# Earlier start of the first two output tiles: h-block slot assignment, order of the last gate projections, and the lead-in to the output loop

A Trainium2 kernel in Tile, reviewed for correctness before it was run.

## The reference

~~~python
import jax, jax.numpy as jnp
from jax import lax
import numpy as np
D_MODEL = 1024
BATCH = 1
SEQ = 256
DEPTH = 1
DEC_BATCH = 1
DEC_SEQ = 2048
PAST_LEN = 512
GRID_W = 64
EXPAND = 2
D_MIX = EXPAND * D_MODEL
D_SSD = D_MIX // 2
D_CONF = D_MIX - D_SSD
SSD_HEAD_DIM = 64
SSD_HEADS = D_SSD // SSD_HEAD_DIM
SSD_GROUPS = 2
HEADS_PER_GROUP = SSD_HEADS // SSD_GROUPS
D_STATE = 128
SSD_CONV_W = 5
SSD_CONV_CH = D_SSD + 2 * SSD_GROUPS * D_STATE
CHUNK = 128
N_DIR = 2
CONF_CONV_W = 31
EPS = 1e-6
I_Z = D_SSD
I_XBC = I_Z + SSD_CONV_CH
I_DT = I_XBC + N_DIR * SSD_HEADS
I_GA = I_DT + D_CONF
I_GB = I_GA + D_CONF
IN_COLS = I_GB + D_CONF
kernel_name = "hybrid_ssd_conformer_diffusion_step"
def rms_norm(x, g):
    xf = x.astype(jnp.float32)
    y = xf * lax.rsqrt(jnp.mean(xf * xf, axis=-1, keepdims=True) + EPS)
    return (y * g.astype(jnp.float32)).astype(x.dtype)
def layer_norm(x, g, b):
    xf = x.astype(jnp.float32)
    mu = jnp.mean(xf, axis=-1, keepdims=True)
    var = jnp.mean(jnp.square(xf - mu), axis=-1, keepdims=True)
    y = (xf - mu) * lax.rsqrt(var + EPS)
    return (y * g.astype(jnp.float32) + b.astype(jnp.float32)).astype(x.dtype)
def depthwise_conv(x, w, b):
    k, ch = w.shape
    out = lax.conv_general_dilated(
        x, w.reshape(k, 1, 1, ch).astype(x.dtype), window_strides=(1, 1),
        padding=((k // 2, k // 2), (0, 0)),
        dimension_numbers=('NHWC', 'HWIO', 'NHWC'), feature_group_count=ch)
    return out + b.astype(x.dtype)
def segsum(a):
    t = a.shape[-1]
    idx = jnp.arange(t)
    xr = jnp.where(idx[:, None] > idx[None, :], a[..., :, None], 0.0)
    s = jnp.cumsum(xr, axis=-2)
    return jnp.where(idx[:, None] >= idx[None, :], s, -jnp.inf)
def ssd_scan(x, dt, a, b_in, c_in, h0):
    bsz, seqlen = x.shape[:2]
    nc = seqlen // CHUNK
    g, r, p, n = SSD_GROUPS, HEADS_PER_GROUP, SSD_HEAD_DIM, D_STATE
    xg = (x * dt[..., None]).reshape(bsz, nc, CHUNK, g, r, p)
    la = (dt * a).reshape(bsz, nc, CHUNK, g, r).transpose(0, 3, 4, 1, 2)
    bc = b_in.reshape(bsz, nc, CHUNK, g, n)
    cc = c_in.reshape(bsz, nc, CHUNK, g, n)
    la_cum = jnp.cumsum(la, axis=-1)
    decay_in = jnp.exp(segsum(la))
    cb = jnp.einsum('bclgn,bcsgn->bgcls', cc, bc)
    y_diag = jnp.einsum('bgcls,bgrcls,bcsgrp->bclgrp', cb, decay_in, xg)
    decay_to_end = jnp.exp(la_cum[..., -1:] - la_cum)
    states = jnp.einsum('bclgn,bgrcl,bclgrp->bcgrpn', bc, decay_to_end, xg)
    h0g = h0.astype(jnp.float32).reshape(bsz, 1, g, r, p, n)
    states = jnp.concatenate([h0g, states], axis=1)
    chunk_tot = jnp.pad(la_cum[..., -1], ((0, 0), (0, 0), (0, 0), (1, 0)))
    decay_chunk = jnp.exp(segsum(chunk_tot))
    states = jnp.einsum('bgrzc,bcgrpn->bzgrpn', decay_chunk, states)
    prev, final = states[:, :-1], states[:, -1]
    y_off = jnp.einsum('bclgn,bcgrpn,bgrcl->bclgrp', cc, prev, jnp.exp(la_cum))
    y = (y_diag + y_off).reshape(bsz, seqlen, SSD_HEADS, p)
    return y, final.reshape(bsz, SSD_HEADS, p, n)
def ssd_branch(z, xbc, dt_raw, conv_w, conv_b, a_log, dt_bias, d_skip, norm_g, h0):
    bsz, seqlen, _ = xbc.shape
    xbc = jax.nn.silu(depthwise_conv(xbc[:, :, None, :], conv_w, conv_b)[:, :, 0, :])
    xs, b_in, c_in = jnp.split(xbc.astype(jnp.float32), [D_SSD, D_SSD + SSD_GROUPS * D_STATE], axis=-1)
    xs = xs.reshape(bsz, seqlen, SSD_HEADS, SSD_HEAD_DIM)
    b_in = b_in.reshape(bsz, seqlen, SSD_GROUPS, D_STATE)
    c_in = c_in.reshape(bsz, seqlen, SSD_GROUPS, D_STATE)
    dt = jax.nn.softplus(dt_raw.astype(jnp.float32).reshape(bsz, seqlen, N_DIR, SSD_HEADS)
                         + dt_bias.astype(jnp.float32))
    a = -jnp.exp(a_log.astype(jnp.float32))
    y_f, h_f = ssd_scan(xs, dt[:, :, 0], a[0], b_in, c_in, h0[:, 0])
    y_b, h_b = ssd_scan(jnp.flip(xs, 1), jnp.flip(dt[:, :, 1], 1), a[1],
                        jnp.flip(b_in, 1), jnp.flip(c_in, 1), h0[:, 1])
    y = y_f + jnp.flip(y_b, 1) + d_skip.astype(jnp.float32)[:, None] * xs
    y = y.reshape(bsz, seqlen, D_SSD) * jax.nn.silu(z.astype(jnp.float32))
    y = rms_norm(y, norm_g)
    return y.astype(z.dtype), jnp.stack([h_f, h_b], axis=1)
def conformer_branch(ga, gb, conv_w, conv_b, ln_g, ln_b):
    h = ga * jax.nn.sigmoid(gb)
    h = depthwise_conv(h, conv_w, conv_b)
    h = layer_norm(h, ln_g, ln_b)
    return jax.nn.silu(h)
def trunk_layer(x, mod, grid, h0, g_pre, g_post, w_in, ssd_conv_w, ssd_conv_b, a_log, dt_bias,
                d_skip, ssd_norm_g, conf_conv_w, conf_conv_b, conf_ln_g, conf_ln_b, w_out):
    bsz, seqlen, _ = x.shape
    shift, scale, gate = jnp.split(mod[:, None, :].astype(x.dtype), 3, axis=-1)
    h = rms_norm(x, g_pre) * (1 + scale) + shift
    u = h @ w_in
    z, xbc, dt_raw, ga, gb, gsil = jnp.split(u, [I_Z, I_XBC, I_DT, I_GA, I_GB], axis=-1)
    y_ssd, h_fin = ssd_branch(z, xbc, dt_raw, ssd_conv_w, ssd_conv_b, a_log, dt_bias, d_skip,
                              ssd_norm_g, h0)
    rows, cols = grid
    y_conf = conformer_branch(ga.reshape(bsz, rows, cols, D_CONF), gb.reshape(bsz, rows, cols, D_CONF),
                              conf_conv_w, conf_conv_b, conf_ln_g, conf_ln_b)
    y_conf = y_conf.reshape(bsz, seqlen, D_CONF) * jax.nn.silu(gsil)
    out = jnp.concatenate([y_ssd.astype(x.dtype), y_conf.astype(x.dtype)], axis=-1) @ w_out
    return x + gate * rms_norm(out, g_post), h_fin
def setup_inputs(seed: int = 0) -> dict:
    key = jax.random.key(seed)
    ks = jax.random.split(key, 24)
    f32 = jnp.float32
    nrm = lambda k, shape, s: jax.random.normal(k, shape, f32) * s
    dt0 = jnp.exp(jax.random.uniform(ks[12], (DEPTH, N_DIR, SSD_HEADS), f32,
                                     np.log(1e-3).astype(np.float32), np.log(1e-1).astype(np.float32)))
    return {
        "x_prompt": nrm(ks[0], (BATCH, SEQ, D_MODEL), 1.0),
        "x_sample": nrm(ks[1], (DEC_BATCH, DEC_SEQ, D_MODEL), 1.0),
        "state_ssd": nrm(ks[2], (DEC_BATCH, DEPTH, N_DIR, SSD_HEADS, SSD_HEAD_DIM, D_STATE), 0.1),
        "c": nrm(ks[3], (DEC_BATCH, D_MODEL), 1.0),
        "c_ctx": nrm(ks[4], (D_MODEL,), 1.0),
        "w_mod": nrm(ks[5], (DEPTH, D_MODEL, 3 * D_MODEL), 0.2 * D_MODEL ** -0.5),
        "b_mod": nrm(ks[6], (DEPTH, 3 * D_MODEL), 0.02),
        "g_pre": 1.0 + nrm(ks[7], (DEPTH, D_MODEL), 0.1),
        "g_post": 1.0 + nrm(ks[8], (DEPTH, D_MODEL), 0.1),
        "w_in": nrm(ks[9], (DEPTH, D_MODEL, IN_COLS), D_MODEL ** -0.5),
        "ssd_conv_w": nrm(ks[10], (DEPTH, SSD_CONV_W, SSD_CONV_CH), SSD_CONV_W ** -0.5),
        "ssd_conv_b": nrm(ks[11], (DEPTH, SSD_CONV_CH), 0.01),
        "ssd_a_log": jnp.log(jax.random.uniform(ks[13], (DEPTH, N_DIR, SSD_HEADS), f32, 1.0, 16.0)),
        "ssd_dt_bias": dt0 + jnp.log(-jnp.expm1(-dt0)),
        "ssd_d": 1.0 + nrm(ks[14], (DEPTH, SSD_HEADS), 0.1),
        "ssd_norm_g": 1.0 + nrm(ks[15], (DEPTH, D_SSD), 0.1),
        "conf_conv_w": nrm(ks[16], (DEPTH, CONF_CONV_W, D_CONF), CONF_CONV_W ** -0.5),
        "conf_conv_b": nrm(ks[17], (DEPTH, D_CONF), 0.01),
        "conf_ln_g": 1.0 + nrm(ks[18], (DEPTH, D_CONF), 0.1),
        "conf_ln_b": nrm(ks[19], (DEPTH, D_CONF), 0.01),
        "w_out": nrm(ks[20], (DEPTH, D_MIX, D_MODEL), D_MIX ** -0.5),
    }
def reference(x_prompt, x_sample, state_ssd, c, c_ctx, w_mod, b_mod, g_pre, g_post, w_in,
              ssd_conv_w, ssd_conv_b, ssd_a_log, ssd_dt_bias, ssd_d, ssd_norm_g,
              conf_conv_w, conf_conv_b, conf_ln_g, conf_ln_b, w_out):
    ctx_b, ctx_len = x_prompt.shape[0], x_prompt.shape[1]
    rows = x_sample.shape[1] // GRID_W
    ctx_grid = (ctx_len, 1)
    lat_grid = (rows, GRID_W)
    silu_ctx = jax.nn.silu(c_ctx)[None, :]
    silu_c = jax.nn.silu(c)
    h0_ctx = jnp.zeros((ctx_b, N_DIR, SSD_HEADS, SSD_HEAD_DIM, D_STATE), jnp.float32)
    xp, xs = x_prompt, x_sample
    ctx_states = []
    for l in range(DEPTH):
        lp = (g_pre[l], g_post[l], w_in[l], ssd_conv_w[l], ssd_conv_b[l], ssd_a_log[l], ssd_dt_bias[l],
              ssd_d[l], ssd_norm_g[l], conf_conv_w[l], conf_conv_b[l], conf_ln_g[l], conf_ln_b[l], w_out[l])
        mod_ctx = silu_ctx @ w_mod[l] + b_mod[l]
        xp, st = trunk_layer(xp, mod_ctx, ctx_grid, h0_ctx, *lp)
        ctx_states.append(st.astype(x_prompt.dtype))
        mod_lat = silu_c @ w_mod[l] + b_mod[l]
        xs, _ = trunk_layer(xs, mod_lat, lat_grid, state_ssd[:, l], *lp)
    new_state_ssd = jnp.stack(ctx_states, axis=1)
    return (xp, xs, new_state_ssd)
_drawn_inputs = setup_inputs
def setup_inputs(seed=0):
    import zlib
    import numpy as np
    out = dict(_drawn_inputs(seed))
    spreads = {}
    factors = {'state_ssd': 8.0,
     'g_post': 5.111,
     'ssd_conv_b': 3.146,
     'ssd_d': 7.882,
     'ssd_norm_g': 5.106,
     'conf_conv_b': 8.0,
     'conf_ln_g': 8.0,
     'conf_ln_b': 64.0}
    for name, (base, spread) in spreads.items():
        noise = np.random.default_rng([zlib.crc32(name.encode()), seed]).standard_normal(out[name].shape)
        drawn = base * np.exp(spread * noise) if base else spread * noise
        out[name] = __import__('jax').numpy.asarray(drawn.astype(out[name].dtype))
    for name, factor in factors.items():
        out[name] = (out[name] * factor).astype(out[name].dtype)
    return out
~~~

## The kernel before

This version passed the check below.

Parts that the change does not touch are left out, as marked.

~~~python
from contextlib import ExitStack
import concourse.bass as bass
import concourse.tile as tile
from concourse import mybir
from concourse.masks import make_identity
from concourse._compat import with_exitstack
F32 = mybir.dt.float32
F32R = mybir.dt.float32r
BF16 = mybir.dt.bfloat16
AF = mybir.ActivationFunctionType
ALU = mybir.AluOpType
MUL, ADD, SUB, MAX, MIN = ALU.mult, ALU.add, ALU.subtract, ALU.max, ALU.min
PSUM = bass.MemoryType.PSUM
DRAM = bass.MemoryType.DRAM
P = 128
D = 1024
KT = D // P
NH = 16
HD = 64
NT = 18
NCTX = 2
LAT = 2048
EPS = 1e-6
HT = (10, 8)
TOK = (0, 256, 768, 1280, 1792)
BNS = (256, 512, 512, 512, 512)
ORDER = ((1, 2, 0), (3, 4))
SLOT = (0, 1, 2, 1, 2)
RAWO = (2, 260, 772, 130, 642)
NF = 3
PREP = 16
Z0, XBC0, DT0, GA0, GB0, GS0 = 0, 1024, 2560, 2592, 3616, 4640
WCOL = [c + j * 128 for c, n in ((XBC0, 12), (GA0, 8), (GB0, 8), (Z0, 8), (GS0, 8)) for j in range(n)]
NCT = 12
N1 = 1280
N2 = 1152
CW = 31
C_CONVW, C_CONVB, C_GPRE, C_NORMG, C_LNG, C_LNB = 0, 60, 72, 80, 88, 96
C_CONFW, C_CONFB, C_C, C_BSH, C_BSC = 104, 352, 360, 376, 384
NCOL = 392
NEG = -1.0e30
LN_FLOOR = 2.0611536181902037e-09
def merge(a, na, b, nb):
    steps, x, y = [], 0, 0
    for _ in range(na + nb):
        if y * na >= x * nb and x < na or y >= nb:
            steps.append(a)
            x += 1
        else:
            steps.append(b)
            y += 1
    return steps
def take(gen, n):
    for _ in range(n):
        yield next(gen, None)
class InOrder:
    def __init__(self, tc, eng):
        self._tc, self._eng, self.on = tc, eng, False
    def __getattr__(self, name):
        f = getattr(self._eng, name)
        if not self.on:
            return f
        return lambda *a, **k: self._tc.keep_in_program_order(f(*a, **k))
@with_exitstack
def backbone_kernel(ctx, tc, xa, xt_in, cols, rows, wconv, conf_b, gp_row, bg_row, state0, w_mod, w_dt, w_in, w_out,
                    y_ctx, y_lat, new_state):
    nc = tc.nc
    G, DMA = nc.gpsimd, nc.sync
    V, S, T = (InOrder(tc, e) for e in (nc.vector, nc.scalar, nc.tensor))
    const = ctx.enter_context(tc.tile_pool(name="const", bufs=1))
    psp = ctx.enter_context(tc.tile_pool(name="psum", bufs=1, space=PSUM))
    drp = ctx.enter_context(tc.tile_pool(name="dram", bufs=1, space=DRAM))
    def bank(tag, name):
        return psp.tile([P, 512], F32, tag=tag, name=name, bufs=3 if tag == "mm" else 5)
    def dram(name, shape):
        return drp.tile(shape, F32, tag=name, name=name)
    XB = [dram(f"xb{h}", [NCT * P, n]) for h, n in ((0, N1), (1, N2))]
    HALO = dram("halo", [NCT, P, 130])
    ZS = [dram(f"zs{h}", [D, HT[h] * P]) for h in range(2)]
    GL = [dram(f"gl{j}", [P, NT * P]) for j in range(KT)]
    GS = [dram(f"gs{h}", [D, HT[h] * P]) for h in range(2)]
    CV = dram("cv", [D, NT * P])
    YP = [dram(f"yp{i}", [P, D]) for i in range(NT)]
    ST = [dram(f"st{i}", [P, D]) for i in range(NT)]
    LT = [dram(f"lt{h}", [HT[h] * 32, P]) for h in range(2)]
    EL = [dram(f"el{h}", [HT[h] * 32, P]) for h in range(2)]
    GGD = dram("ggd", [2, D])
    WHD = [dram(f"whd{t}", [P, D]) for t in range(len(WCOL))]
    WLD = [dram(f"wld{t}", [P, D]) for t in range(len(WCOL))]
    def xb_slice(i, c0, n):
        h = 0 if i < 9 else 1
        off = i * P if i < 2 else (258 + (i - 2) * P if i < 9 else (i - 9) * P)
        return XB[h][c0 * P:(c0 + n) * P, off:off + P].rearrange("(c p) t -> p c t", p=P)
    def place(i):
        return (0, i) if i < HT[0] else (1, i - HT[0])
    def chan_slice(buf, i):
        h, il = place(i)
        return buf[h][:, il * P:(il + 1) * P].rearrange("(c p) t -> p c t", p=P)
    gaps = iter(range(9))
    def gap(pool, n):
        pool.tile([P, n // 4], F32, name=f"gap{next(gaps)}")
    gap(const, 96)
    ident = const.tile([P, P], F32, name="ident")
    make_identity(nc, ident)
    cv = const.tile([P, NCOL], F32, name="cv")
    DMA.dma_start(cv, cols)
    nhalf = const.tile([P, 1], F32, name="nhalf")
    G.memset(nhalf, -0.5)
    ones = const.tile([P, P], F32, name="ones")
    G.memset(ones, 1.0)
    eTb = const.tile([P, NT, NH], F32, name="eTb")
    S1 = const.tile([P, 2, KT], F32, name="S1")
    SH = const.tile([P, 2, KT], F32, name="SH")
    b3 = lambda t: t.rearrange("p (h c) -> p h c", c=HD)
    bh = lambda t: t.unsqueeze(2).to_broadcast([P, 8, HD])
    def rstd_of(pool, ms, name):
        r = pool.tile([P, 1], F32, tag="rstd", name=name, bufs=4)
# ... lines 118 to 142 left out
    wp = ph_h.enter_context(tc.tile_pool(name="wp", bufs=1, side="right"))
    evp = ph_h.enter_context(tc.tile_pool(name="evp", bufs=1, side="right"))
    ph_b = [ExitStack() for _ in range(3)]
    hps = [None] * 3
    for b in (2, 1, 0):
        hps[b] = ph_b[b].enter_context(tc.tile_pool(name=f"hp{b}", bufs=1, side="right"))
    ph_a = ExitStack()
    pa = ph_a.enter_context(tc.tile_pool(name="pa", bufs=1))
    ph_c = ExitStack()
    cp = ph_c.enter_context(tc.tile_pool(name="cp", bufs=1, side="right"))
    def ev(name):
        return evp.tile([P, 512], F32, tag="ev", name=name, bufs=3)
    def big(name):
        return cp.tile([P, D], F32, tag="x4", name=name, bufs=3)
    def slab(name):
        return cp.tile([P, 1284], F32, tag="c5", name=name, bufs=5)
    sc = pa.tile([P, 2, 8], F32, name="sc")
    rw = pa.tile([P, 64], F32, name="rw")
    dcol = pa.tile([P, 8], F32, name="dcol")
    nega = pa.tile([P, 32], F32, name="nega")
    cwh = pa.tile([P, 72], F32, name="cwh")
    V.tensor_scalar(cwh, cv[:, 0:72], 0.5, None, MUL)
    cfb2 = pa.tile([P, 8], F32, name="cfb2")
    V.tensor_scalar(cfb2, cv[:, C_CONFB:C_CONFB + 8], 2.0, None, MUL)
    wdr = pa.tile([P, KT, 32], F32, name="wdr")
    eTf = pa.tile([P, NT, NH], F32, name="eTf")
    gap(pa, 32)
    wdt = pa.tile([P, KT * 64 + 64], F32R, name="wdt")
    G.memset(wdt[:, KT * 64:].bitcast(F32), 0.0)
    DT = pa.tile([P, HT[0], 32], F32, name="DT")
    WB = pa.tile([P, NT, 32], F32, name="WB")
    WS = pa.tile([P, NT, 32], F32, name="WS")
    Sf = [pa.tile([P, 512], F32, name=f"Sf{g}") for g in range(2)]
# ... lines 176 to 180 left out
    def load_x(b):
        for i in range(TOK[b] // P, (TOK[b] + BNS[b]) // P):
            xin[i] = cp.tile([P, D], F32, tag="x4", name=f"xin{i}", bufs=3)
            DMA.dma_start(xin[i], xa[i * P:(i + 1) * P, :])
    def modulation(h):
        mp = bank("mm", f"mp{h}")
        for k in range(KT):
            if h == 1 and k in (4, 5):
                wm = None
                if k == 4:
                    wm = pa.tile([P, 2, 512], F32, tag="xT", name=f"wm{h}_{k}", bufs=1)
            elif h == 1 and k > 5:
                wm = cp.tile([P, 2, 512], F32, tag="x4", name=f"wm{h}_{k}", bufs=3)
            else:
                w = 2 if h else 4
                if k % w == 0:
                    wms = hps[0 if h else 2].tile([P, w, 2, 512], F32, tag="ab"[k // w], name=f"wm{h}_{k}")
                wm = wms[:, k % w]
            src = w_mod[k * P:(k + 1) * P, 0:2 * D].rearrange("p (s c) -> p s c", s=2)[:, :, h * 512:(h + 1) * 512]
            if wm is None:
                wm = [pa.tile([P, 512], F32, tag=f"el{e}", name=f"wm{h}_{k}{e}", bufs=1) for e in range(2)]
# ... lines 202 to 224 left out
    def hprep(b, out):
        o, BN = TOK[b], BNS[b]
        nt = BN // P
        hh = hps[SLOT[b]].tile([P, KT, BN], F32R, tag="a", name=f"hh{b}")
        hl = hps[SLOT[b]].tile([P, KT, BN], F32R, tag="b", name=f"hl{b}")
        out[b] = (hh, hl)
        a = 1 if b == 0 else 0
        rs = []
        ts = {}
        def load_t(k):
            ts[k] = pa.tile([P, 512], F32, tag=f"lb{k % 2}", name=f"ht{b}_{k}", bufs=4)[:, :BN]
# ... lines 236 to 246 left out
        for t in range(nt):
            i = o // P + t
            ms = evp.tile([P, 1], F32, tag="ms", name=f"ms{i}", bufs=4)
            if b == 1:
                V.tensor_scalar(ms, pms[t][:, 0:1], 1.0 / D, EPS, MUL, ADD)
            else:
                xt = xin.pop(i)
                S.activation(xt, xt, AF.Square, accum_out=ms)
                V.tensor_scalar(ms, ms, 1.0 / D, EPS, MUL, ADD)
            rs.append(rstd_of(evp, ms, f"xr{i}"))
        yield
        pr = bank("ss", f"pr{b}")
        for t in range(nt):
            T.matmul(pr[:, t * P:(t + 1) * P], rs[t].to_broadcast([P, P]), ident, start=True, stop=True)
        def split(k):
            t = ts.pop(k)
            S.copy(hh[:, k, :], t)
            V.tensor_tensor(hl[:, k, :], t, hh[:, k, :].bitcast(F32), SUB)
        for k in range(KT):
# ... lines 266 to 269 left out
            S.activation(t, t, AF.Identity, bias=SH[:, a, k:k + 1], scale=S1[:, a, k:k + 1])
            if k > 0 and not (b == 1 and k == 4):
                split(k - 1)
            if b == 1 and k == 3:
                split(k)
            yield
        split(KT - 1)
        yield
    def dt_block(b, hb):
        o, BN = TOK[b], BNS[b]
        nt = BN // P
        hh, hl = hb[b]
        pd = bank("ss", f"pd{b}")
        for k in range(KT):
# ... lines 284 to 299 left out
    def load_w(half, c0):
        t = WCOL.index(c0)
        wl = wp.tile([P, KT, P], F32R, tag="wl", name=f"wl{c0}_{half}", bufs=3)
        wh = wp.tile([P, KT, P], F32R, tag="wh", name=f"wh{c0}_{half}", bufs=3)
# ... lines 304 to 308 left out
        for u in range(2):
            ks = slice(4 * u, 4 * u + 4)
            wr = wp.tile([P, 4, P], F32, tag="wr", name=f"wr{c0}_{u}", bufs=2)
# ... lines 312 to 318 left out
    for half in range(2):
        cs = [XBC0 + ct * P for ct in range(NCT)]
        for j in range(8):
            cs += [GB0 + j * P, GA0 + j * P]
        cs += [Z0 + j * P for j in range(8)] + [GS0 + j * P for j in range(8)]
        wcols += [(half, c) for c in cs]
    wq = []
    def next_w():
        while len(wq) < 3 and wcols:
            wq.append(load_w(*wcols.pop(0)))
        return wq.pop(0)
    def mm_cm(ps, w, h):
        wh, wl = w
        hh, hl = h
        BN = hh.shape[2]
# ... lines 334 to 338 left out
    def dt_post(half):
        n = HT[half]
        sl = slice(half * HT[0], half * HT[0] + n)
        tb = pa.tile([P, D], F32, tag="xT", name=f"dtb{half}", bufs=1)
        dt = pa.tile([P, 512], F32, tag="yo", name=f"dtv{half}", bufs=1)[:, 0:n * 32].rearrange("p (i h) -> p i h", h=32)
# ... lines 344 to 372 left out
        tri = pa.tile([P, 512], F32, tag="sb", name=f"tri{half}", bufs=1)[:, 0:2 * P].rearrange("p (d l) -> p d l", d=2)
# ... lines 374 to 402 left out
        yield
    def xbc_unit(half, ct, hb, tails):
        w = next_w()
        raw = slab(f"raw{half}_{ct}")
# ... lines 407 to 412 left out
        for b in ORDER[half]:
            ps = bank("mm", f"xp{half}_{ct}_{b}")
            yield from mm_cm(ps, w, hb[b])
            S.copy(raw[:, RAWO[b]:RAWO[b] + BNS[b]], ps[:, 0:BNS[b]])
        tails.append(conv5(half, ct, raw))
    def conv5(half, ct, raw):
# ... lines 419 to 432 left out
        yield
    def xbc_phase(half, first, hb, prep, tails, dtp):
        def tail_step():
            if tails and next(tails[0], 0) == 0:
                tails.pop(0)
                if tails:
# ... lines 439 to 441 left out
        for b in range(nb):
            s = 0
            dts.append(dt_block(ORDER[half][b], hb))
            for u in first:
                for _ in range(8):
                    s += 1
                    if half == 0 and b == 0 and u is not first[-1]:
                        continue
                    next(u)
                    if b < nb - 1 and s * PREP // (8 * NF) > (s - 1) * PREP // (8 * NF):
                        next(prep[b], None)
                    if s > 10 and s % 2 and dts:
                        next(dts[0], None)
            if b < nb - 1:
# ... lines 456 to 463 left out
        m = 0
        for _ in chain(xbc_unit(half, ct, hb, tails) for ct in range(NF, NCT)):
            m += 1
            if m % (5, 3)[half] == 0:
# ... lines 468 to 475 left out
    gl_done = set()
    def gab_unit(half, j, hb):
        wb = next_w()
        wa = next_w()
        gl_done.discard(j)
        for b in ORDER[half]:
            BN, o = BNS[b], TOK[b]
            pg = bank("mm", f"gb{half}_{j}_{b}")
            yield from mm_cm(pg, wb, hb[b])
            th = ev(f"gth{half}_{j}_{b}")[:, :BN]
            S.activation(th, pg[:, :BN], AF.Tanh, scale=0.5)
            pa_ = bank("mm", f"ga{half}_{j}_{b}")
            yield from mm_cm(pa_, wa, hb[b])
            V.scalar_tensor_tensor(th, th, 1.0, pa_[:, :BN], ADD, MUL)
            DMA.dma_start(GL[j][:, o:o + BN], th)
        if half:
            gl_done.add(j)
    def silu_unit(half, c0, dst, j, hb, order=None):
        w = next_w()
        for b in order or ORDER[half]:
            BN, o = BNS[b], TOK[b] - half * HT[0] * P
            ps = bank("mm", f"sp{half}_{c0}_{j}_{b}")
            yield from mm_cm(ps, w, hb[b])
            th = ev(f"sth{half}_{c0}_{j}_{b}")[:, :BN]
            S.activation(th, ps[:, :BN], AF.Tanh, scale=0.5)
# ... lines 501 to 544 left out
    def lat_load(j, lp):
        kd = lp.tile([P, 32, 32], F32, tag="kd", name=f"kd{j}", bufs=2)
        x = lp.tile([P, 32, 64], F32, tag="cx", name=f"cx{j}", bufs=2)
        lat_in[j] = kd, x
        for a in range(4):
            rs = slice(a * 32, (a + 1) * 32)
            src = bass.AP(tensor=wconv.tensor, offset=(j * 4 + a) * 64 * 32, ap=[[32, 32], [1, 1024]])
            DMA.dma_start(kd[rs].rearrange("p r g -> p (r g)"), src)
            DMA.dma_start(x[rs], GL[j][:, 256:].rearrange("(g a) (r w) -> a r g w", a=4, w=64)[a])
    def lat_conv(j, lp, cbb, more):
        if j not in lat_in:
# ... lines 556 to 558 left out
        kt = lp.tile([P, 32, 32], F32, tag="kt", name=f"kt{j}", bufs=1)
# ... lines 560 to 563 left out
        vt = lp.tile([P, 32, 64], F32, tag="cvv", name=f"cvv{j}", bufs=1)
        for h in range(2):
            ps = {a: bank("ss", f"cp{j}_{a}") for a in (2 * h, 2 * h + 1)}
            for q in range(8):
                for u in range(4):
                    for a in ps:
                        rs = slice(a * 32, (a + 1) * 32)
                        T.matmul(ps[a][u * 32:(u + 1) * 32, q * 64:(q + 1) * 64], kt[rs, u * 8 + q, :], x[rs, u * 8 + q, :],
                                 start=True, stop=True)
            yield
# ... lines 574 to 580 left out
    def pass_a(i):
        half, il = place(i)
        xT = pa.tile([P, 8, P], F32, tag="xT", name=f"xT{i}", bufs=1)
        DMA.dma_start(xT, xb_slice(i, 0, 8))
        bc = pa.tile([P, 4, P], F32, tag="bc", name=f"bc{i}", bufs=2)
        DMA.dma_start(bc, xb_slice(i, 8, 4))
        el = {}
        if i != 0:
            for g in range(2):
                el[g] = pa.tile([P, 4, P], F32, tag=f"el{g}", name=f"el{i}{g}", bufs=1)
        E = {}
        def load_lb(g, hq):
            for d in range(2):
                lb = pa.tile([P, 4, P], F32, tag=f"lb{d}", name=f"lb{i}{g}{hq}{d}", bufs=4)
# ... lines 595 to 598 left out
        def mask(g, hq):
            if i != 0:
                q = 2 * hq
                for j in range(2):
                    rs = slice(j * HD, (j + 1) * HD)
                    S.activation(el[g][rs, q:q + 2, :], E[g, hq, 0][rs, j::2, :], AF.Exp)
            for d in range(2):
                sg = 1 - 2 * d
# ... lines 607 to 623 left out
        def x_out(g):
            xt[g] = pa.tile([P, 512], F32, tag="xt", name=f"xt{i}{g}", bufs=2)
            S.copy(xt[g], px[g])
        xw = {}
        def weigh(g, d):
            w = pa.tile([P, 512], F32, tag="xw", name=f"xw{i}{g}{d}", bufs=1)
            wh = pa.tile([P, 512], F32R, tag="xwh", name=f"xwh{i}{g}{d}", bufs=2)
            wl = pa.tile([P, 512], F32R, tag="xwl", name=f"xwl{i}{g}{d}", bufs=2)
# ... lines 632 to 656 left out
        def carry(g):
            if i != 0:
                V.tensor_tensor(b3(Sf[g]), b3(Sf[g]), bh(eTf[:, i, g * 8:(g + 1) * 8]), MUL)
                w = pa.tile([P, 4, P], F32, tag="yo", name=f"yo{i}{g}", bufs=1)
# ... lines 661 to 665 left out
        def keep(g):
            sb = pa.tile([P, 512], F32, tag="sb", name=f"sb{i}{g}", bufs=1)
# ... lines 668 to 670 left out
        def skip(g):
            yg[g] = pa.tile([P, 4, P], F32, tag="yg", name=f"yg{i}{g}", bufs=2)
# ... lines 673 to 692 left out
        bth = pa.tile([P, 2, P], F32R, tag="bth", name=f"bth{i}", bufs=1)
        btl = pa.tile([P, 2, P], F32R, tag="btl", name=f"btl{i}", bufs=1)
        cb = pa.tile([P, 2, P], F32, tag="cb", name=f"cb{i}", bufs=1)
# ... lines 696 to 737 left out
        yield
        diag(1, 1)
        state(1, 1)
        carry(1)
        yield
        keep(1)
        close(1)
        yield
        if i == NCTX - 1:
            state_out(0, Sf, lambda n: pa.tile([P, 512], F32, tag="yo", name=n, bufs=1))
            state_in(0, Sf, big("sti0").rearrange("p (q n) -> p q n", n=P))
            yield
    def scan(tiles):
        gens = [pass_a(i) for i in tiles]
        live, t = [], 0
        while gens or live:
            if gens and t % 7 == 0:
                live.append(gens.pop(0))
            for g in list(live):
                if next(g, 0) == 0:
                    live.remove(g)
            t += 1
            yield
    def interleave(blocks, side, n):
        done = 0
        total = len(side)
        for a, _ in enumerate(blocks):
            want = min(total, -(-total * (a + 1) // n))
            while done < want:
                next(side[done], None)
                done += 1
        while done < total:
            next(side[done], None)
            done += 1
    def chain(gens):
        for g in gens:
            yield from g
    def run(gen):
        for _ in gen:
            pass
    def post(half, nb):
        return chain([gab_unit(half, j, hb) for j in range(8)] + [silu_unit(half, Z0, ZS, j, hb) for j in range(8)]
                     + [silu_unit(half, GS0, GS, j, hb) for j in range(nb)])
    hb = {}
    mod = modulation(1)
    prep = hprep(1, hb)
    tails = []
    first = [xbc_unit(0, ct, hb, tails) for ct in range(NF)]
    next(prep)
    run(modulation(0))
    DMA.dma_start(wdr.rearrange("p k n -> p (k n)"), w_dt)
    for _ in range(4):
        next(prep)
        next(mod)
    next(mod)
    for _ in range(4):
        next(first[0])
        next(first[1])
        next(mod)
    next(prep)
    for _ in range(4):
        next(prep, None)
        next(first[0])
        next(first[1])
    run(prep)
    DMA.dma_start(rw, rows[0:64].partition_broadcast(P))
    for j in range(2):
        DMA.dma_start(dcol[j * HD:(j + 1) * HD],
                      rows[64:80].rearrange("(q j) -> j q", j=2)[j].partition_broadcast(HD))
    S.activation(nega, rw[:, 32:64], AF.Exp)
    V.tensor_scalar(nega, nega, -1.0, None, MUL)
    wd4 = wdt[:, 0:KT * 64].rearrange("p (k q n) -> p k q n", q=2, n=32)
    V.tensor_copy(wd4[:, :, 0, :], wdr)
    V.tensor_tensor(wd4[:, :, 1, :], wdr, wd4[:, :, 0, :].bitcast(F32), SUB)
    xbc_phase(0, first, hb, [hprep(2, hb), hprep(0, hb)], tails, dt_post(0))
    extra = chain([gate_rows()] + [ctx_conv(j, big) for j in range(4)])
    interleave(post(0, 6), merge(scan(range(9)), 68, extra, 9 + 4 * 13), 90 * 8)
    last = [silu_unit(0, GS0, GS, j, hb, (1, 2, 0)) for j in (6, 7)]
    prep = hprep(3, hb)
    s = 0
    for b in range(3):
        for u in last:
            for _ in range(8):
                next(u)
                if b > 0:
                    s += 1
                    if s % 2 == 0:
                        next(prep, None)
    for u in last:
        run(u)
    run(prep)
    tails = []
    first = [xbc_unit(1, ct, hb, tails) for ct in range(NF)]
    xbc_phase(1, first, hb, [hprep(4, hb)], tails, dt_post(1))
    ph_c.close()
    ph_b[0].close()
    ph_l = ExitStack()
    lp = ph_l.enter_context(tc.tile_pool(name="lp", bufs=1, side="right"))
    cbb = lp.tile([P, 8, 32], F32, name="cbb")
    for u in range(4):
        DMA.dma_start(cbb[u * 32:(u + 1) * 32],
                      conf_b.rearrange("(j u n) -> u j n", u=4, n=32)[u].partition_broadcast(32))
    blocks = post(1, 5)
    cg = lambda name: lp.tile([P, D], F32, tag="cg", name=name, bufs=2)
    lat = lambda j: lat_conv(j, lp, cbb, gl_done.__contains__)
    extra = chain(f for j in range(4) for f in (lat(2 * j), ctx_conv(j + 4, cg), lat(2 * j + 1)))
    sc_ = scan(range(9, NT))
    run(take(blocks, 24))
    interleave(take(blocks, 24), [sc_] * 4, 24)
    interleave(take(blocks, 344), merge(sc_, 63, extra, 8 * 6 + 4 * 13), 344)
    run(sc_)
    run(extra)
    ph_l.close()
    ph_a.close()
    ph_1 = ExitStack()
    wo1 = ph_1.enter_context(tc.tile_pool(name="wo1", bufs=1))
    gap(wo1, 192)
    p0 = ph_1.enter_context(tc.tile_pool(name="p0", bufs=1))
    WH, WL = {}, {}
    def load_wo(k, pool):
        wl = pool.tile([P, D], F32R, name=f"wol{k}", tag=f"wol{k}")
        wh = pool.tile([P, D], F32R, name=f"woh{k}", tag=f"woh{k}")
        wr = p0.tile([P, D], F32, tag=("yh", "yl")[k % 2], name=f"wst{k}", bufs=2)
        DMA.dma_start(wr, w_out[k * P:(k + 1) * P, :])
        if k < 8:
            g = cv[:, C_NORMG + k:C_NORMG + k + 1]
            S.activation(wh, wr, AF.Copy, scale=g)
            V.scalar_tensor_tensor(wl, wr, g, wh.bitcast(F32), MUL, SUB)
        else:
            S.copy(wh, wr)
            V.tensor_tensor(wl, wr, wh.bitcast(F32), SUB)
        WH[k], WL[k] = wh, wl
    y8 = lambda t: t.rearrange("p (q l) -> p q l", l=P)
    Sb = [p0.tile([P, 512], F32, name=f"Sb{g}") for g in range(2)]
    def sum8(out, t, v):
        V.tensor_tensor(t, v[:, 0:4, :], v[:, 4:8, :], ADD)
        V.tensor_tensor(t[:, 0:2, :], t[:, 0:2, :], t[:, 2:4, :], ADD)
        V.tensor_tensor(out, t[:, 0, :], t[:, 1, :], ADD)
        return out
    sl = {}
    def ssd_load(i):
        first = i == NCTX - 1
        t = sl[i] = {}
        if not first:
            t["ct"] = p1.tile([P, 2, P], F32, tag="ct", name=f"ct{i}", bufs=1)
            DMA.dma_start(t["ct"], xb_slice(i, 10, 2))
            t["el"] = p1.tile([P, 8, P], F32, tag="el", name=f"elb{i}", bufs=1)
            decay_rows(t["el"], i, 1)
        t["y"] = p1.tile([P, 8, P], F32, tag="y", name=f"y{i}", bufs=2)
        DMA.dma_start(t["y"].rearrange("p q l -> p (q l)"), YP[i])
        t["z"] = p1.tile([P, 8, P], F32, tag="z", name=f"z{i}", bufs=2)
        DMA.dma_start(t["z"], chan_slice(ZS, i))
    def st_load(i):
        sl[i]["st"] = p1.tile([P, D], F32, tag="st", name=f"stl{i}", bufs=1)
        DMA.dma_start(sl[i]["st"], ST[i])
    def state_mm(i):
        if i != NCTX - 1:
            sl[i]["po"] = [bank("ss", f"qo{i}{g}") for g in range(2)]
            for g, po in enumerate(sl[i]["po"]):
                for q in range(4):
                    T.matmul(po[:, q * P:(q + 1) * P], Sb[g][:, q * P:(q + 1) * P], sl[i]["ct"][:, g, :],
                             start=True, stop=True)
    def state_decay(i, g):
        if i != NCTX - 1:
            for h in range(8):
                cs = slice(h * HD, (h + 1) * HD)
                S.activation(Sb[g][:, cs], Sb[g][:, cs], AF.Copy, scale=eTb[:, i, 8 * g + h:8 * g + h + 1])
    def state_add(i):
        for g in range(2):
# ... lines 907 to 909 left out
            else:
                V.tensor_tensor(Sb[g], Sb[g], sg, ADD)
    def y_state(i):
        if i != NCTX - 1:
            el, y = sl[i]["el"], sl[i]["y"]
            for g, po in enumerate(sl[i]["po"]):
                gs = slice(4 * g, 4 * g + 4)
                V.tensor_tensor(el[:, gs, :], el[:, gs, :], y8(po), MUL)
            V.tensor_tensor(y, y, el, ADD)
    def y_gate(i):
        y, z = sl[i]["y"], sl[i]["z"]
        V.tensor_tensor(y, y, z, MUL)
        S.activation(z, y, AF.Square)
    def y_sum(i):
        z = sl[i]["z"]
        zr = p1.tile([P, P], F32, tag="zr", name=f"zr{i}", bufs=1)
# ... lines 926 to 929 left out
    def norms(i, yz, nq):
        pm = bank("ss", f"pm{i}")
        src = [(c, e, t[1]) for c, e, t in ((0, 4.0 * EPS, yz), (1, EPS, nq)) if t]
        for c, e, t in src:
            T.matmul(pm[:, c:c + 1], t, ones[:, 0:1], start=True, stop=True)
        rs = []
        for c, e, t in src:
            ms = p1.tile([P, 1], F32, tag=f"ms{c}", name=f"yms{i}{c}", bufs=2)
            V.tensor_scalar(ms, pm[:, c:c + 1], 1.0 / D, e, MUL, ADD)
            rs.append((c, rstd_of(p1, ms, f"yr{i}{c}")))
        return rs
    def spread(i, rs):
        pb = bank("ss", f"pn{i}")
        for c, r in rs:
            T.matmul(pb[:, c * P:(c + 1) * P], r.to_broadcast([P, P]), ident, start=True, stop=True)
        return pb
    def hl(pool, tag, bufs, i, y):
        yh = pool.tile([P, 8, P], F32R, tag=tag + "h", name=f"{tag}h{i}", bufs=bufs)
        yl = pool.tile([P, 8, P], F32R, tag=tag + "l", name=f"{tag}l{i}", bufs=bufs)
# ... lines 949 to 955 left out
    state_in(1, Sb, p0.tile([P, 8, P], F32, tag="yl", name="sti1", bufs=2))
    p1 = ph_1.enter_context(tc.tile_pool(name="p1", bufs=1))
    order = list(range(NT - 1, NCTX - 1, -1)) + [1, 0]
    gg = {}
    def load_gg(a):
        t = p3.tile([P, D], F32, tag="gg", name=f"gg{a}", bufs=1)
        DMA.dma_start(t, GGD[a].partition_broadcast(P))
        gg[a] = t
    def conf_load(i):
        n = p2.tile([P, 8, P], F32, tag="cn", name=f"cn{i}", bufs=2)
        DMA.dma_start(n, CV[:, i * P:(i + 1) * P].rearrange("(c p) t -> p c t", p=P))
        return n
    def conf_sum(i, n):
        v = p2.tile([P, 8, P], F32, tag="v", name=f"v{i}", bufs=2)
        return v, sum8(v[:, 0, :], v[:, 0:4, :], n)
    def conf_mean(i, t):
        mean = bank("ss", f"cm{i}")[:, 0:P]
        T.matmul(mean, ones, t, start=True, stop=True)
        return mean
    def conf_centre(n, mean):
        V.scalar_tensor_tensor(n, rows8(mean), -1.0 / D, n, MUL, ADD)
    def conf_square(v, n):
        S.activation(v, n, AF.Square)
        return v
    def conf_sqsum(i, v):
        return v, sum8(p2.tile([P, P], F32, tag="nq", name=f"nq{i}", bufs=1), v[:, 0:4, :], v)
    def gs_load(i):
        gs = p2.tile([P, 8, P], F32, tag="gs", name=f"gsl{i}", bufs=1)
        DMA.dma_start(gs, chan_slice(GS, i))
        return gs
    def conf_scale(n, pb):
        V.tensor_tensor(n, n, rows8(pb[:, P:2 * P]), MUL)
    def conf_silu(n, v):
        for k in range(8):
            S.activation(v[:, k, :], n[:, k, :], AF.Silu, bias=cv[:, C_LNB + k:C_LNB + k + 1],
                         scale=cv[:, C_LNG + k:C_LNG + k + 1])
    def conf_gate(v, gs):
        V.scalar_tensor_tensor(v, v, 0.5, gs, MUL, MUL)
    def out_part(pso, hl, k0, k1, ns=(0, 1)):
        a, b = hl[:2]
        for k in range(k0, k1):
            for m, (lhs, w) in enumerate(((a, WH[k]), (a, WL[k]), (b, WH[k]))):
                for n in ns:
                    T.matmul(pso[n], lhs[:, k % 8, :], w[:, n * 512:(n + 1) * 512],
                             start=(k == 0 and m == 0), stop=(k == 15 and m == 2))
    fin = {}
    def finish_squares(i):
        x = p3.tile([P, D], F32, tag="xr", name=f"xr{i}", bufs=1)
        DMA.dma_start(x, xa[i * P:(i + 1) * P, :])
        o = p3.tile([P, D], F32, tag="o", name=f"o{i}", bufs=2)
        ms = p3.tile([P, 2], F32, tag="ms2", name=f"oms{i}", bufs=2)
        for n in range(2):
            S.activation(o[:, n * 512:(n + 1) * 512], pso[i][n], AF.Square, accum_out=ms[:, n:n + 1])
        fin[i] = x, o, ms
    def finish_power(i):
        x, o, ms = fin[i]
        V.tensor_tensor(ms[:, 0:1], ms[:, 0:1], ms[:, 1:2], ADD)
        V.tensor_scalar(ms[:, 0:1], ms[:, 0:1], 1.0 / D, EPS, MUL, ADD)
        fin[i] = x, o, rstd_of(p3, ms[:, 0:1], f"or{i}")
    def finish_gate(i):
        x, o, r = fin[i]
        g = gg[1 if i < NCTX else 0]
        for n in range(2):
            cs = slice(n * 512, (n + 1) * 512)
            V.scalar_tensor_tensor(o[:, cs], pso[i][n], r, g[:, cs], MUL, MUL)
    def finish_add(i, halves=False):
        x, o, r = fin.pop(i)
        dst = y_ctx[i * P:(i + 1) * P, :] if i < NCTX else y_lat[(i - NCTX) * P:(i - NCTX + 1) * P, :]
        for cs in (slice(0, 512), slice(512, D)) if halves else (slice(0, D),):
            V.tensor_tensor(o[:, cs], o[:, cs], x[:, cs], ADD)
            DMA.dma_start(dst[:, cs], o[:, cs])
    pso = {}
    def banks(i):
        pso[i] = [bank("ss" if i % 2 and q else "mm", f"op{i}_{q}") for q in range(2)]
    i = order[0]
    wo2 = ph_1.enter_context(tc.tile_pool(name="wo2", bufs=1))
    run(take(blocks, 5))
    ssd_load(i)
    st_load(i)
    state_mm(i)
    y_state(i)
    y_gate(i)
    yz = y_sum(i)
    for g in range(2):
        state_decay(i, g)
    state_add(i)
    run(take(blocks, 5))
    for k in range(6, 9):
        load_wo(k, wo2)
        run(take(blocks, 8))
    run(blocks)
    last = [silu_unit(1, GS0, GS, j, hb) for j in range(5, 8)]
    for b in range(2):
        for m, u in enumerate(last):
            run(take(u, 8))
            if b == 0 and m == 1:
                rs = norms(i, yz, None)
            if b == 1 and m == 0:
                ssd_scale(i, yz[0], spread(i, rs))
                yh = hl(p0, "y", 2, i, yz[0])
                lo(yh)
                ph_b[1].close()
                p2 = ph_1.enter_context(tc.tile_pool(name="p2", bufs=1))
                n = conf_load(i)
                v, t = conf_sum(i, n)
                conf_centre(n, conf_mean(i, t))
    for u in last:
        run(u)
    v, nq = conf_sqsum(i, conf_square(v, n))
    conf_scale(n, spread(i, norms(i, None, (v, nq))))
    gs = gs_load(i)
    conf_silu(n, v)
    conf_gate(v, gs)
    ph_b[2].close()
    ph_h.close()
    p3 = ph_1.enter_context(tc.tile_pool(name="p3", bufs=1))
    wo4 = ph_1.enter_context(tc.tile_pool(name="wo4", bufs=1, side="right"))
    for k in range(9, 16):
        load_wo(k, wo4)
    load_gg(0)
    i = order[1]
    ssd_load(i)
    st_load(i)
    n = conf_load(i)
    state_mm(i)
    y_state(i)
    y_gate(i)
    yz = y_sum(i)
    for g in range(2):
        state_decay(i, g)
    v2, t = conf_sum(i, n)
    conf_centre(n, conf_mean(i, t))
    nq = conf_sqsum(i, conf_square(v2, n))
    gs = gs_load(i)
    ssd_load(order[2])
    n2 = conf_load(order[2])
    V.on = S.on = T.on = True
    for a, i in enumerate(order):
        last = a + 1 == NT
        nxt = order[a + 1] if a + 1 < NT else None
        nx2 = order[a + 2] if a + 2 < NT else None
        banks(i)
        pt = hl(p2, "p", 1, i, v)
        out_part(pso[i], yh, 0, 1)
        rs = None if last else norms(nxt, yz, nq)
        if a:
            finish_squares(order[a - 1])
        lo(pt)
        out_part(pso[i], yh, 1, 4)
        if nxt is not None:
            state_add(nxt)
            pb = spread(nxt, rs)
        if nx2 is not None:
            st_load(nx2)
            v2, t = conf_sum(nx2, n2)
        if a:
            finish_power(order[a - 1])
        out_part(pso[i], yh, 4, 5)
        if nx2 is not None:
            state_mm(nx2)
        if nxt is not None:
            y = yz[0]
            ssd_scale(nxt, y, pb)
            yhn = hl(p0, "y", 2, nxt, y)
            conf_scale(n, pb)
            v = nq[0]
            conf_silu(n, v)
        out_part(pso[i], yh, 5, 8)
        if nx2 is not None:
            mean = conf_mean(nx2, t)
        if nxt is not None:
            lo(yhn)
        if a:
            if order[a - 1] == 1:
                load_gg(1)
            finish_gate(order[a - 1])
        out_part(pso[i], pt, 8, 10)
        if nx2 is not None:
            y_state(nx2)
            state_decay(nx2, 0)
            conf_centre(n2, mean)
            conf_square(v2, n2)
        if nxt is not None:
            conf_gate(v, gs)
        if nx2 is not None:
            y_gate(nx2)
            state_decay(nx2, 1)
            gs = gs_load(nx2)
            nq = conf_sqsum(nx2, v2)
        if a:
            finish_add(order[a - 1])
        if nx2 is not None:
            yz = y_sum(nx2)
        if a + 3 < NT:
            ssd_load(order[a + 3])
            n, n2 = n2, conf_load(order[a + 3])
        else:
            n = n2
        if last:
            out_part(pso[i], pt, 10, 16, (0,))
            out_part(pso[i], pt, 10, 16, (1,))
        else:
            out_part(pso[i], pt, 10, 16)
            yh = yhn
    finish_squares(i)
    finish_power(i)
    finish_gate(i)
    finish_add(i, True)
    V.on = S.on = T.on = False
    state_out(1, Sb, lambda n: p1.tile([P, D], F32, tag="z", name=n, bufs=2)[:, 0:512])
    ph_1.close()
_SHAPES = [((NCTX * P, D), "float32"), ((LAT, D), "float32"), ((2, NH, HD, P), "float32")]
def kernel(**inputs):
# ... lines 1169 to 1212 left out
    args = [nc.dram_tensor(k, v.shape, mybir.dt.from_np(v.dtype), kind="ExternalInput").ap() for k, v in arrays.items()]
    for i, (shape, dtype) in enumerate(_SHAPES):
        args.append(nc.dram_tensor(f"out_{i}", shape, mybir.dt.from_np(np.dtype(dtype)), kind="ExternalOutput").ap())
# ... lines 1216 to 1221 left out
~~~

## The change

The change moves the preparation of the first two output tiles (17 and 16) under the last three gate-projection units, so the tensor engine stays busy while the vector and scalar engines work. Blocks 3 and 4 swap h-slots and the last units run block 4 before block 3. Slot 1 is now closed one step of the `last` loop earlier, its space becomes pool `p2`, and both tiles' loads, layer-norm statistics and first gating fit into the remaining projection work.

~~~diff
--- before.py
+++ after.py
@@ -24,9 +24,9 @@
 HT = (10, 8)
 TOK = (0, 256, 768, 1280, 1792)
 BNS = (256, 512, 512, 512, 512)
 ORDER = ((1, 2, 0), (3, 4))
-SLOT = (0, 1, 2, 1, 2)
+SLOT = (0, 1, 2, 2, 1)
 RAWO = (2, 260, 772, 130, 642)
 NF = 3
 PREP = 16
 Z0, XBC0, DT0, GA0, GB0, GS0 = 0, 1024, 2560, 2592, 3616, 4640
@@ -811,9 +811,9 @@
     V.tensor_tensor(wd4[:, :, 1, :], wdr, wd4[:, :, 0, :].bitcast(F32), SUB)
     xbc_phase(0, first, hb, [hprep(2, hb), hprep(0, hb)], tails, dt_post(0))
     extra = chain([gate_rows()] + [ctx_conv(j, big) for j in range(4)])
     interleave(post(0, 6), merge(scan(range(9)), 68, extra, 9 + 4 * 13), 90 * 8)
-    last = [silu_unit(0, GS0, GS, j, hb, (1, 2, 0)) for j in (6, 7)]
+    last = [silu_unit(0, GS0, GS, j, hb, (2, 1, 0)) for j in (6, 7)]
     prep = hprep(3, hb)
     s = 0
     for b in range(3):
         for u in last:
@@ -1038,56 +1038,60 @@
     yz = y_sum(i)
     for g in range(2):
         state_decay(i, g)
     state_add(i)
+    i1 = order[1]
+    ssd_load(i1)
+    st_load(i1)
     run(take(blocks, 5))
     for k in range(6, 9):
         load_wo(k, wo2)
         run(take(blocks, 8))
     run(blocks)
-    last = [silu_unit(1, GS0, GS, j, hb) for j in range(5, 8)]
+    last = [silu_unit(1, GS0, GS, j, hb, (4, 3)) for j in range(5, 8)]
     for b in range(2):
         for m, u in enumerate(last):
             run(take(u, 8))
             if b == 0 and m == 1:
                 rs = norms(i, yz, None)
-            if b == 1 and m == 0:
+                state_mm(i1)
+                y_state(i1)
+                y_gate(i1)
+            if b == 0 and m == 2:
                 ssd_scale(i, yz[0], spread(i, rs))
                 yh = hl(p0, "y", 2, i, yz[0])
                 lo(yh)
+                yz = y_sum(i1)
+                for g in range(2):
+                    state_decay(i1, g)
                 ph_b[1].close()
                 p2 = ph_1.enter_context(tc.tile_pool(name="p2", bufs=1))
-                n = conf_load(i)
-                v, t = conf_sum(i, n)
-                conf_centre(n, conf_mean(i, t))
+                nn = [conf_load(i), conf_load(i1)]
+                gs = gs_load(i)
+                vv = [conf_sum(j, n) for j, n in zip((i, i1), nn)]
+                for (v, t), j, n in zip(vv, (i, i1), nn):
+                    conf_centre(n, conf_mean(j, t))
+                    conf_square(v, n)
+                nq = conf_sqsum(i, vv[0][0])
+            if b == 1 and m == 0:
+                rs = norms(i, None, nq)
+                nq = conf_sqsum(i1, vv[1][0])
+            if b == 1 and m == 1:
+                n, v = nn[0], vv[0][0]
+                conf_scale(n, spread(i, rs))
+                conf_silu(n, v)
+                conf_gate(v, gs)
+                n = nn[1]
+                gs = gs_load(i1)
     for u in last:
         run(u)
-    v, nq = conf_sqsum(i, conf_square(v, n))
-    conf_scale(n, spread(i, norms(i, None, (v, nq))))
-    gs = gs_load(i)
-    conf_silu(n, v)
-    conf_gate(v, gs)
     ph_b[2].close()
     ph_h.close()
     p3 = ph_1.enter_context(tc.tile_pool(name="p3", bufs=1))
     wo4 = ph_1.enter_context(tc.tile_pool(name="wo4", bufs=1, side="right"))
     for k in range(9, 16):
         load_wo(k, wo4)
     load_gg(0)
-    i = order[1]
-    ssd_load(i)
-    st_load(i)
-    n = conf_load(i)
-    state_mm(i)
-    y_state(i)
-    y_gate(i)
-    yz = y_sum(i)
-    for g in range(2):
-        state_decay(i, g)
-    v2, t = conf_sum(i, n)
-    conf_centre(n, conf_mean(i, t))
-    nq = conf_sqsum(i, conf_square(v2, n))
-    gs = gs_load(i)
     ssd_load(order[2])
     n2 = conf_load(order[2])
     V.on = S.on = T.on = True
     for a, i in enumerate(order):
~~~

## The check

The check is the build for the chip, then a run in the instruction-level simulator with its race detector on. The run must end, and the outputs must be finite and agree with the reference within bounds. The ways it can end:

A. it passes
B. a data race: two accesses to the same memory (SBUF, PSUM or DRAM) that nothing orders, a PSUM bank conflict among them
C. a semaphore race: a wait that different increments can meet, or an increment or clear that is not ordered with a wait and can change what the wait sees
D. deadlock or hang: instructions wait on each other for ever, whether the build finds the cycle, the simulator stops, or the run times out
E. NaN or inf turns up in an output or on the way
F. wrong values: finite, but they differ from the reference by more than the check allows
G. a read of memory that was never written or still holds another tile's data, or an access out of bounds
H. the build refuses the kernel: no space, an operand or instruction that the hardware rules do not allow, or a check of the builder such as low-precision accumulation
I. the chip stops the program with an error

## The review, before the run

**Slot swap.** `SLOT = (0, 1, 2, 2, 1)` puts block 3 where block 2 was and block 4 where block 1 was.
- In half 0 the last units now run `(2, 1, 0)`, and `hprep(3)` starts only at `b > 0`. Both units have then issued their block 2 matmuls.
- `hprep(4)` fills slot 1 during `xbc_phase(1, ...)`, after block 1 is finished.
- All four blocks are 512 wide, so sizes match.

**Closing slot 1.** `ph_b[1].close()` now comes at `b == 0 and m == 2`. Each `mm_cm` yields 8 times: `90 * 8` steps for `post(0, 6)` is 48+24+18 = 90 calls. After `take(u, 8)` on three units, every block 4 matmul has been issued. The right-hand pools still close in stack order, and `p2` has the same tags as before. Safe.

**p1 and p2 buffers.**
- `ct`, `el` and `st` (one buffer each) are loaded for tile 16 after tile 17's last use, `state_add(i)`.
- `zr` for 16 is written after `norms(i, yz, None)` has read 17's.
- `y`, `z`, `cn` and `v` have two buffers for two live tiles.
- `nq` for 17 is read by `norms(i, None, nq)` one line before it is replaced.
- `gs` for 16 follows `conf_gate(v, gs)`.

**State chain.** `state_mm(i1)` follows `state_add(17)`, and `state_decay(i1, g)` follows `state_mm(i1)`. `state_add(16)` stays in the loop.

**PSUM.** The "mm" tag has three banks for three suspended units, as before. The "ss" tiles are all read by code that precedes the next need. No slot cycle found.

**Values entering the loop.** `v` is tile 17's; `n`, `nq`, `yz` and `gs` are tile 16's; `yh` is tile 17's. These are the expected ones.

**DRAM reads moved earlier.**
- `ssd_load(i1)` reads ZS. The Z0 units end at step 384 of `post(1, 5)`, and the last eviction is issued at step 385. At least 397 steps have run by then. Safe.
- CV, YP and ST are complete after `run(extra)` and `run(sc_)`.
- `gs_load` is not safe.

**Least trusted place: `gs = gs_load(i)` under `b == 0 and m == 2`.** It reads `chan_slice(GS, 17)`, which is `GS[1][:, 896:1024]` over all eight channel groups. Columns 512 to 1023 belong to block 4, and groups j = 5, 6, 7 come from the three `last` units.

In `silu_unit` the eviction (tanh, product, store to `dst`) stands after `yield from mm_cm(ps, w, hb[b])`. After exactly eight `next` calls the unit is suspended at the eighth yield inside `mm_cm`. The matmuls are issued, but the eviction and its store are not. They are issued only at the unit's next resumption, in pass `b == 1`. The final `for u in last: run(u)` exists for the same reason.

When `gs_load(17)` is issued, rows 640 to 1023 of those columns therefore have no earlier write. Tile orders accesses by program order, so it makes the later stores wait for this read (WAR). It cannot supply the missing RAW edge.

`gs_load(i1)` at `b == 1 and m == 1` repeats the fault on a smaller scale. Tile 16 needs columns 768 to 895, also in block 4. Units 5 and 6 have resumed and stored, but unit 7 has not, so rows 896 to 1023 are unwritten. The old code called `gs_load` only after `run(u)` on every unit.

**Consequence.** `GS[1]` is a DRAM tile with its own tag and this region was never filled, so the simulator supplies NaN. `conf_gate` multiplies it into `v`. `hl(p2, "p", 1, i, v)` feeds `out_part`, where the contraction spreads NaN over every column of tiles 17 and 16 in `y_lat`. It is not a race, since read and later write are ordered, only the wrong way round. Whether the tool names the unwritten read or the NaN is the remaining doubt. Filling memory with NaN points to the NaN being what is reported.

Chances: A 4%, B 2%, C 1%, D 3%, E 49%, F 6%, G 32%, H 2%, I 1%.

Forecast: E.

## The result

The version produced NaN or inf.

~~~text
NonfiniteError: gs1_77 has 49152 nan elements, 37.5%
~~~

## The repair

A later version passed the same check. Against the failing version:

~~~diff
--- before.py
+++ after.py
@@ -1060,31 +1060,32 @@
                 ssd_scale(i, yz[0], spread(i, rs))
                 yh = hl(p0, "y", 2, i, yz[0])
                 lo(yh)
                 yz = y_sum(i1)
                 for g in range(2):
                     state_decay(i1, g)
                 ph_b[1].close()
                 p2 = ph_1.enter_context(tc.tile_pool(name="p2", bufs=1))
                 nn = [conf_load(i), conf_load(i1)]
-                gs = gs_load(i)
                 vv = [conf_sum(j, n) for j, n in zip((i, i1), nn)]
                 for (v, t), j, n in zip(vv, (i, i1), nn):
                     conf_centre(n, conf_mean(j, t))
                     conf_square(v, n)
                 nq = conf_sqsum(i, vv[0][0])
             if b == 1 and m == 0:
                 rs = norms(i, None, nq)
                 nq = conf_sqsum(i1, vv[1][0])
             if b == 1 and m == 1:
                 n, v = nn[0], vv[0][0]
                 conf_scale(n, spread(i, rs))
                 conf_silu(n, v)
+            if b == 1 and m == 2:
+                gs = gs_load(i)
                 conf_gate(v, gs)
                 n = nn[1]
                 gs = gs_load(i1)
     for u in last:
         run(u)
     ph_b[2].close()
     ph_h.close()
     p3 = ph_1.enter_context(tc.tile_pool(name="p3", bufs=1))
     wo4 = ph_1.enter_context(tc.tile_pool(name="wo4", bufs=1, side="right"))
~~~

## Which parts matter

Each of these was run through the same check:

- only the part of the repair at lines 1082 to 1082 (from `conf_gate(v, gs)`) of the failing version: produced NaN or inf, as before

## Why

**The lines.** The fault is the load placed under `if b == 0 and m == 2:`, `gs = gs_load(i)`. At that point `i` is `order[0]`, tile 17. `place(17)` gives half 1, local index 7, so `chan_slice(GS, i)` reads columns 896 to 1023 of all 1024 rows of `GS[1]`. Those columns lie in block 4, which covers 512 to 1023 because `TOK[4] - HT[0] * P` is 1792 - 1280.

**Who writes them.** `blocks = post(1, 5)` writes channel groups 0 to 4. Groups 5, 6 and 7 come from `last = [silu_unit(1, GS0, GS, j, hb, (4, 3)) for j in range(5, 8)]`. In `silu_unit`, the `S.activation(th, ps[:, :BN], AF.Tanh, scale=0.5)` that begins the eviction stands after `yield from mm_cm(ps, w, hb[b])`. The store to `GS` is among the lines left out and must come later still.

`run(take(u, 8))` makes eight `next` calls, which leaves a unit at the last yield inside `mm_cm`. Its block 4 matmuls are issued, but its eviction waits for the first `next` of pass `b == 1`. After `m == 2` of pass 0, all three units stand there.

**The message.** The slice has 1024 * 128 = 131072 elements. Three unwritten groups are 3 * 128 * 128 = 49152, which is 37.5%. The tool reports exactly this, on `gs1_77`. The name matches `GS[1]`, created as `gs1`, so the NaN is counted in the DRAM source of the load. Tile follows program order: the later stores are ordered after this read, not before it.

**The second load.** `gs = gs_load(i1)` under `b == 1 and m == 1` had the same defect on a smaller scale. Units 5 and 6 had resumed, unit 7 had not. It would have shown 16384 elements, 12.5%, so it is not the load reported.

**The repair.** Two pieces act together. Deleting the early `gs = gs_load(i)` removes the reported read. Inserting `if b == 1 and m == 2:` with `gs = gs_load(i)` puts both loads after unit 7's resumption, when all three block 4 evictions have been issued. Tile then sees the stores first and makes the loads wait for them. This is a cure.

`conf_gate(v, gs)`, `n = nn[1]` and `gs = gs_load(i1)` move unchanged under the new condition. The tag `gs` has one buffer, so tile 16's load follows tile 17's gate. The slot swap, the unit order and the statistics are untouched.

**The part run.** With only the insertion, NaN remained. That version differs from the passing one only by still holding the early load, so that line alone is enough to fail the check. A correct second load does not excuse it.

**Not settled.** The part run's message is not shown. Moving only tile 17's load, with tile 16's left at `m == 1`, was not run.

## On a chip

By the code, yes. The load would take whatever DRAM held in three of the eight channel groups of tile 17 and one of tile 16, and Tile's ordering makes the right stores land after the read, so `conf_gate` would multiply arbitrary values into `v` and from there into `y_lat`. What DRAM holds there on a chip is not shown, so the result may be finite and wrong rather than NaN.

## The review in hindsight

The review named the line, the mechanism and the letter. The deciding step was to ask where a generator stands after exactly eight `next` calls: "The matmuls are issued, but the eviction and its store are not." It then named the missing area, rows 640 to 1023 of tile 17's columns. That is 384 * 128 = 49152 elements, the number in the message.

It used the same delayed eviction to clear `ssd_load(i1)`: the Z0 units end at step 384, their last eviction is issued at 385, and at least 397 steps had run. One rule applied to both loads separated the safe early read from the unsafe one.

One detail went further than the run. The review followed the NaN through `conf_gate` and `out_part` to `y_lat`. The tool stopped at the source, with the count taken on `gs1_77`, before any arithmetic on the values needed to happen. The review left open whether the unwritten read or the NaN would be reported, so this does not weaken its forecast.

## What to carry to other kernels

When a load is moved up between steps of generator-driven work, count the `next` calls and find the yield where each producer stands. Matmuls being issued does not mean that the eviction and store after the last yield have been issued.

Tile orders accesses as the program states them, so a read placed before its writer becomes a write that waits for the read, with no complaint about ordering. Where the NaN is counted in the region that the producers write, before any arithmetic has spread it, as here, the count divided by the size of one producer's share suggests how many producers had not yet stored.
